# A change to a kernel

A Trainium2 kernel in Tile for eight cores. Each change is traced through the code before it is run; then its result is given, and at the end why.

## The reference

~~~python
import jax, jax.numpy as jnp
from jax import lax
import numpy as np
D_MODEL = 1024
BATCH = 1
SEQ = 512
DEPTH = 1
DEC_BATCH = 1
DEC_SEQ = 1024
PAST_LEN = 128
N_FOURIER_GROUPS = 4
FOURIER_GROUP_DIM = 128
FOURIER_WIDTH = N_FOURIER_GROUPS * FOURIER_GROUP_DIM
N_RET_HEADS = 8
RET_QK_DIM = 64
RET_V_DIM = 128
RET_QK_WIDTH = N_RET_HEADS * RET_QK_DIM
RET_V_WIDTH = N_RET_HEADS * RET_V_DIM
CHUNK = 128
ROPE_THETA = 10000.0
D_FF = 2816
CONV_WIDTH = 3
NORM_EPS = 1e-6
GN_EPS = 1e-5
IN_SPLITS = [FOURIER_WIDTH, RET_QK_WIDTH, RET_QK_WIDTH, RET_V_WIDTH, RET_V_WIDTH, D_MODEL, D_MODEL]
IN_WIDTH = sum(IN_SPLITS)
kernel_name = "hybrid_fnet_retention_convglu_encoder"
def rms_norm(x, g):
    xf = x.astype(jnp.float32)
    y = xf * lax.rsqrt(jnp.mean(xf * xf, axis=-1, keepdims=True) + NORM_EPS)
    return (y * g.astype(jnp.float32)).astype(x.dtype)
def rotary(x):
    s, d = x.shape[1], x.shape[-1]
    inv = ROPE_THETA ** (-jnp.arange(0, d, 2, dtype=jnp.float32) / d)
    ang = jnp.arange(s, dtype=jnp.float32)[:, None] * inv[None, :]
    cos = jnp.cos(ang)[None, :, None, :]
    sin = jnp.sin(ang)[None, :, None, :]
    xf = x.astype(jnp.float32)
    x1, x2 = xf[..., : d // 2], xf[..., d // 2:]
    return jnp.concatenate([x1 * cos - x2 * sin, x1 * sin + x2 * cos], axis=-1)
def fourier_mix(f):
    b, s, _ = f.shape
    fg = f.reshape(b, s, N_FOURIER_GROUPS, FOURIER_GROUP_DIM).astype(jnp.float32)
    y = jnp.fft.fft2(fg, axes=(1, 3), norm="ortho").real
    return y.reshape(b, s, FOURIER_WIDTH).astype(f.dtype)
def retention_direction(q, k, v, log_gamma, include_diag):
    b, s, h, dk = q.shape
    dv = v.shape[-1]
    n_chunks = s // CHUNK
    def chunks(t):
        return t.reshape(b, n_chunks, CHUNK, h, t.shape[-1]).transpose(1, 0, 3, 2, 4)
    qc, kc, vc = chunks(q), chunks(k), chunks(v)
    pos = jnp.arange(CHUNK, dtype=jnp.float32)
    diff = pos[:, None] - pos[None, :]
    mask = (diff >= 0) if include_diag else (diff > 0)
    inner_decay = jnp.where(mask[None], jnp.exp(log_gamma[:, None, None] * jnp.maximum(diff, 0.0)[None]), 0.0)
    q_decay = jnp.exp(log_gamma[:, None] * (pos + 1.0)[None])[..., None]
    k_decay = jnp.exp(log_gamma[:, None] * (CHUNK - 1.0 - pos)[None])[..., None]
    chunk_decay = jnp.exp(log_gamma * CHUNK)[:, None, None]
    def step(state, inp):
        qi, ki, vi = inp
        scores = jnp.einsum('bhqd,bhkd->bhqk', qi, ki) * inner_decay
        o = jnp.einsum('bhqk,bhke->bhqe', scores, vi) + jnp.einsum('bhqd,bhde->bhqe', qi * q_decay, state)
        state = chunk_decay * state + jnp.einsum('bhkd,bhke->bhde', ki * k_decay, vi)
        return state, o
    s0 = jnp.zeros((b, h, dk, dv), jnp.float32)
    _, o = lax.scan(step, s0, (qc, kc, vc))
    return o.transpose(1, 0, 3, 2, 4).reshape(b, s, h, dv)
def bidirectional_retention(q, k, v, g, decay_logit):
    b, s = q.shape[0], q.shape[1]
    log_gamma = jax.nn.log_sigmoid(decay_logit.astype(jnp.float32))
    qr = rotary(q) * (RET_QK_DIM ** -0.5)
    kr = rotary(k)
    vf = v.reshape(b, s, N_RET_HEADS, RET_V_DIM).astype(jnp.float32)
    o_fwd = retention_direction(qr, kr, vf, log_gamma[0], True)
    o_bwd = retention_direction(qr[:, ::-1], kr[:, ::-1], vf[:, ::-1], log_gamma[1], False)[:, ::-1]
    o = o_fwd + o_bwd
    mu = jnp.mean(o, axis=-1, keepdims=True)
    var = jnp.mean(jnp.square(o - mu), axis=-1, keepdims=True)
    o = (o - mu) * lax.rsqrt(var + GN_EPS)
    return o.reshape(b, s, RET_V_WIDTH).astype(v.dtype) * jax.nn.silu(g)
def encoder_layer(x, norm1_g, w_in, w_four_proj, w_ret_proj, w_out, ret_decay_logit,
                  norm2_g, w_up, conv_w, conv_b, w_down):
    b, s, _ = x.shape
    u = rms_norm(x, norm1_g)
    proj = u @ w_in
    f, q, k, v, g_ret, g_a, g_b = jnp.split(proj, list(np.cumsum(IN_SPLITS[:-1])), axis=-1)
    branch_a = fourier_mix(f) @ w_four_proj
    q = q.reshape(b, s, N_RET_HEADS, RET_QK_DIM)
    k = k.reshape(b, s, N_RET_HEADS, RET_QK_DIM)
    branch_b = bidirectional_retention(q, k, v, g_ret, ret_decay_logit) @ w_ret_proj
    merged = jax.nn.sigmoid(g_a) * branch_a + jax.nn.sigmoid(g_b) * branch_b
    x = x + merged @ w_out
    u2 = rms_norm(x, norm2_g)
    h_gate, h_val = jnp.split(u2 @ w_up, 2, axis=-1)
    hp = jnp.pad(h_gate, ((0, 0), (1, 1), (0, 0)))
    h_conv = hp[:, :-2] * conv_w[0] + hp[:, 1:-1] * conv_w[1] + hp[:, 2:] * conv_w[2] + conv_b
    x = x + (jax.nn.gelu(h_conv, approximate=False) * h_val) @ w_down
    return x
def setup_float32(seed: int = 0) -> dict:
    key = jax.random.key(0)
    ks = jax.random.split(key, 16)
    f32 = jnp.float32
    gamma0 = 1.0 - 2.0 ** (-5.0 - np.arange(N_RET_HEADS, dtype=np.float32))
    logit0 = jnp.asarray(np.log(gamma0 / (1.0 - gamma0)).astype(np.float32))
    decay_logit = logit0[None, None, :] + 0.05 * jax.random.normal(ks[7], (DEPTH, 2, N_RET_HEADS), f32)
    return {
        "x_prompt": jax.random.normal(ks[0], (BATCH, SEQ, D_MODEL), f32),
        "x_sample": jax.random.normal(ks[1], (DEC_BATCH, DEC_SEQ, D_MODEL), f32),
        "norm1_g": 1.0 + 0.02 * jax.random.normal(ks[2], (DEPTH, D_MODEL), f32),
        "w_in": jax.random.normal(ks[3], (DEPTH, D_MODEL, IN_WIDTH), f32) * D_MODEL ** -0.5,
        "w_four_proj": jax.random.normal(ks[4], (DEPTH, FOURIER_WIDTH, D_MODEL), f32) * FOURIER_WIDTH ** -0.5,
        "w_ret_proj": jax.random.normal(ks[5], (DEPTH, RET_V_WIDTH, D_MODEL), f32) * RET_V_WIDTH ** -0.5,
        "w_out": jax.random.normal(ks[6], (DEPTH, D_MODEL, D_MODEL), f32) * D_MODEL ** -0.5,
        "ret_decay_logit": decay_logit,
        "norm2_g": 1.0 + 0.02 * jax.random.normal(ks[8], (DEPTH, D_MODEL), f32),
        "w_up": jax.random.normal(ks[9], (DEPTH, D_MODEL, 2 * D_FF), f32) * D_MODEL ** -0.5,
        "conv_w": jax.random.normal(ks[10], (DEPTH, CONV_WIDTH, D_FF), f32) * CONV_WIDTH ** -0.5,
        "conv_b": 0.01 * jax.random.normal(ks[11], (DEPTH, D_FF), f32),
        "w_down": jax.random.normal(ks[12], (DEPTH, D_FF, D_MODEL), f32) * D_FF ** -0.5,
        "final_norm_g": 1.0 + 0.02 * jax.random.normal(ks[13], (D_MODEL,), f32),
    }
def reference_float32(x_prompt, x_sample, norm1_g, w_in, w_four_proj, w_ret_proj, w_out, ret_decay_logit,
              norm2_g, w_up, conv_w, conv_b, w_down, final_norm_g):
    def trunk(x):
        for l in range(DEPTH):
            x = encoder_layer(x, norm1_g[l], w_in[l], w_four_proj[l], w_ret_proj[l], w_out[l],
                              ret_decay_logit[l], norm2_g[l], w_up[l], conv_w[l], conv_b[l], w_down[l])
        return rms_norm(x, final_norm_g)
    y_prompt = trunk(x_prompt)
    y_sample = trunk(x_sample)
    return (y_prompt, y_sample)
_drawn_inputs = setup_float32
def setup_float32(seed=0):
    import zlib
    import numpy as np
    out = dict(_drawn_inputs(seed))
    spreads = {}
    factors = {'norm1_g': 3.409, 'norm2_g': 4.077, 'conv_b': 23.395, 'final_norm_g': 7.509}
    for name, (base, spread) in spreads.items():
        noise = np.random.default_rng([zlib.crc32(name.encode()), seed]).standard_normal(out[name].shape)
        drawn = base * np.exp(spread * noise) if base else spread * noise
        out[name] = __import__('jax').numpy.asarray(drawn.astype(out[name].dtype))
    for name, factor in factors.items():
        out[name] = (out[name] * factor).astype(out[name].dtype)
    return out
def setup_inputs():
    return {k: jnp.asarray(v).astype(jnp.bfloat16) for k, v in setup_float32(0).items()}
def reference(**inputs):
    out = reference_float32(**{k: v.astype(jnp.float32) for k, v in inputs.items()})
    return jax.tree.map(lambda v: v.astype(jnp.bfloat16), out)
~~~

## The kernel

This version passes the check below. Parts that the changes do not touch are left out, as marked.

~~~python
import math
import ml_dtypes
import numpy as np
import concourse.bass as bass
import concourse.tile as tile
from concourse import mybir
from concourse.libnrt import (
    PhysicalAddress,
    get_dma_mask_from_physical,
    logical_to_physical_core_id,
)
BF = mybir.dt.bfloat16
F32 = mybir.dt.float32
I32 = mybir.dt.int32
AF = mybir.ActivationFunctionType
OP = mybir.AluOpType
AX = mybir.AxisListType
NCOL = 1542
PB = 2
SB = 516
XN = 1584
XPB = 16
XSB = 544
def input_shard_spec():
    return {"ret_decay_logit": (None, None, ("core_a", "core_b", "hbm"))}
def _tables():
    t = {}
    inv = 10000.0 ** (-np.arange(0, 64, 2, dtype=np.float64) / 64)
    ang = np.arange(1024)[:, None] * inv[None, :]
    c, s = np.cos(ang), np.sin(ang)
    rope = np.concatenate([c, -s, s], axis=1)
    t["rope"] = rope.reshape(8, 128, 96).transpose(1, 0, 2).astype(ml_dtypes.bfloat16)
    a = 2 * np.pi * ((np.arange(256)[:, None] * np.arange(512)[None, :]) % 512) / 512
    tab = np.stack([np.cos(a), -np.sin(a)], 0).reshape(2, 2, 128, 512)
    t["fs"] = tab.transpose(2, 0, 1, 3).astype(ml_dtypes.bfloat16)
    p1 = 2 * np.pi * np.arange(512) / 1024
    p2 = 2 * np.pi * np.arange(256) / 512
    tw = np.concatenate(
        [np.cos(p1).reshape(4, 128), np.cos(p2).reshape(2, 128), np.sin(p1).reshape(4, 128), np.sin(p2).reshape(2, 128)], 0
    )
    t["tw"] = tw.T.astype(np.float32)
    a = 2 * np.pi * ((np.arange(128)[:, None] * np.arange(128)[None, :]) % 128) / 128
    cc, ss = np.cos(a) / math.sqrt(128), np.sin(a) / math.sqrt(128)
    t["ch"] = np.concatenate(
        [cc[:, 64:65], cc[:, 0:32], 0 * ss[:, 64:65], ss[:, 0:32], cc[:, 32:33], cc[:, 32:64], -ss[:, 32:33], ss[:, 32:64]], 1
    ).astype(ml_dtypes.bfloat16)
    j = np.arange(128)[:, None].astype(np.float64)
    i = np.arange(128)[None, :].astype(np.float64)
    eq = np.where(j < 64, i + 1, 128 - i)
    pos = np.concatenate([eq, np.maximum(i - j, 0), np.maximum(j - i, 0), 127 - j, j], 1)
    t["pos"] = pos.astype(ml_dtypes.bfloat16)
    t["pair4"] = (np.equal.outer(np.arange(128) % 32, np.arange(128) % 32) / 1024).astype(np.float32)
    t["pair"] = (np.equal.outer(np.arange(128) % 64, np.arange(128) % 64) / 1024).astype(np.float32)
    mk = np.zeros((128, 2, 2, 66))
    mk[np.arange(65), 0, 0, np.arange(1, 66)] = 1
    mk[127, 0, 1, 0] = 1
    mk[np.arange(63, 128), 1, 0, np.arange(65)] = 1
    mk[0, 1, 1, 65] = 1
    t["mk"] = mk.reshape(128, 264).astype(ml_dtypes.bfloat16)
    t["id"] = np.eye(128).astype(ml_dtypes.bfloat16)
    return t
def _a2a_masks(src_phys, dst_phys):
    taken = 0
    out = {}
    order = sorted(range(8), key=lambda r: bin(get_dma_mask_from_physical(src_phys, dst_phys[r])).count("1"))
    for r in order:
        free = get_dma_mask_from_physical(src_phys, dst_phys[r]) & ~taken
        es = [e for e in range(16) if free >> e & 1][:2]
        assert len(es) == 2
        m = sum(1 << e for e in es)
        taken |= m
        out[r] = m
    return out
def kernel(tc: tile.TileContext, ins: dict, outs: list) -> None:
    nc = tc.nc
    tabs = {k: nc.inline_tensor(v, name="tab_" + k) for k, v in _tables().items()}
    x_p, x_s = ins["x_prompt"], ins["x_sample"]
    w_in = ins["w_in"]
    with (
        tc.sbuf_pool(name="big", bufs=1) as big,
        tc.psum_pool(name="ps", bufs=1) as ps,
    ):
        A1, A2, BB, CC = 0, 49920, 49920 + 90112, 49920 + 90112 + 49152
        cnt = [0]
        def at(off, shape, dt, name):
            return big.tile(shape, dt, name=name, offset=off)
        class Bump:
            def __init__(self, off, end):
                self.off, self.end = off, end
            def __call__(self, shape, dt, name):
                n = int(np.prod(shape[1:])) * mybir.dt.size(dt)
                n = (n + 31) // 32 * 32
                t = at(self.off, shape, dt, name)
                self.off += n
                assert self.off <= self.end, (name, self.off, self.end)
                return t
        def mm():
            cnt[0] += 1
            return ps.tile([128, 512], F32, name=f"mm{cnt[0]}", tag="mm", bufs=8)
        def tr():
            return mm()[:].bitcast(BF).rearrange("p (a b) -> p a b", b=128)
        c = Bump(CC, CC + 23456)
        ident = c([128, 128], BF, "ident")
        ones = c([128, 128], BF, "ones")
        vecs = c([128, 113], F32, "vecs")
        xo = c([128, 8, 196], BF, "xo")
        uo = c([128, 8, 196], BF, "uo")
        sgr = c([128, 8, 196], BF, "sgr")
        ta = c([128, 8, 196], BF, "ta")
        tb = c([128, 8, 196], BF, "tb")
        yrecv = c([128, 4, 196], BF, "yrecv")
        rrecv = c([128, 8, 196], BF, "rrecv")
        small = c([128, 128], F32, "small")
        onesf = c([128, 128], F32, "onesf")
        mcol = c([128, 1], BF, "mcol")
        nhalf = c([128, 4], F32, "nhalf")
        nexp = c([128, 2], F32, "nexp")
        dg = c([128, 196], BF, "dg")
        lgb = c([128, 2], BF, "lgb")
        xT = at(A1, [128, 8, XN], BF, "xT")
        sq8 = [at(A1 + 25344 + 4096 * i, [128, 8, 256], BF, f"sq8_{i}") for i in range(3)]
        sq4 = [at(A1 + 37632 + 3072 * i, [128, 4, 256], BF, f"sq4_{i}") for i in range(2)]
        sq2 = [at(A1 + 39680 + 3072 * i, [128, 2, 256], BF, f"sq2_{i}") for i in range(2)]
        sqsum = at(A1 + 43776, [128, XN], BF, "sqsum")
        a = Bump(A2, A2 + 90112)
        o_raw = a.off
        a.off += 2048
        wqk = a([128, 8, 128], BF, "wqk")
        wv = a([128, 8, 128], BF, "wv")
        qq = at(o_raw, [128, 12, 128], BF, "qq")
        zk = at(o_raw + 3072, [128, 12, 64], BF, "zk")
        o_t = a.off
        wfT = a([128, 8, 128], BF, "wfT")
        vrows = a([128, 128], BF, "vrows")
        vrows1 = a([128, 128], BF, "vrows1")
        chn = a([128, 66], BF, "chn")
        mk = a([128, 132], BF, "mk")
        kf0 = a([128, 12, 128], BF, "kf0")
        kb0 = a([128, 12, 128], BF, "kb0")
        wall = a([128, 8, 322], BF, "wall")
        fsT = a([128, 2, 2, 512], BF, "fsT")
        lhsC = a([128, 6, 128], BF, "lhsC")
        lhsS = a([128, 6, 128], BF, "lhsS")
        lc2 = a([128, 6, 128], BF, "lc2")
        ls2 = a([128, 6, 128], BF, "ls2")
        ftm = a([128, 3, 4, 66], BF, "ftm")
        rope = a([128, 8, 96], BF, "rope")
        rtmp = [a([128, 4, 128], BF, f"rtmp{i}") for i in range(4)]
        pos = a([128, 386], BF, "pos")
        tw = a([128, 12], F32, "tw")
        rob = a([128, 196], BF, "rob")
        dtm = a([128, 128], F32, "dtm")
        qdec = a([128, 128], BF, "qdec")
        dmat = a([128, 128], BF, "dmat")
        proj = a([128, 12, 322], BF, "proj")
        qkT = a([128, 3, 8, 128], BF, "qkT")
        qfbT = a([128, 12, 128], BF, "qfbT")
        sT = a([128, 12, 128], BF, "sT")
        S = a([128, 12, 128], F32, "S")
        Sb = a([128, 12, 128], BF, "Sb")
        o_osq = a.off
        osq = [a([128, 4, 128], BF, f"osq{i}") for i in range(2)]
        rtok = [a([128, 4, 128], BF, f"rtok{i}") for i in range(2)]
        ybuf = a([64, NCOL], BF, "ybuf")
        o_rbuf = a.off
        rbuf = a([128, NCOL], BF, "rbuf")
        wg = [at(BB + 8192 * i, [128, 8, 512], BF, f"wg{i}") for i in range(6)]
        wfour = at(A1 + 25344, [128, 4, 1024], BF, "wfour")
        wret = at(A1 + 25344 + 8192, [128, 8, 1024], BF, "wret")
        wout = at(A1, [128, 8, 1024], BF, "wout")
        sc = nc.scalar
        sy = nc.sync
        ve = nc.vector
        gp = nc.gpsimd
        pe = nc.tensor
        wz = at(o_osq, [128, 512], BF, "wz")
        ve.memset(ones[:], 1.0)
        ve.memset(wz[:], 0.0)
        gp.dma_start(out=ident[:], in_=tabs["id"][:, :])
        gp.dma_start(out=vrows1[0:8, :], in_=ins["norm1_g"][0].rearrange("(k p) -> k p", p=128))
        gp.dma_start(out=lgb[:], in_=ins["ret_decay_logit"][0].rearrange("a b -> b a").to_broadcast([128, 2]))
        sy.dma_start_transpose(out=xT[:, :, XSB : XSB + 128], in_=x_s[0, 0:128, :])
        gp.memset(nexp[:], math.e)
        gp.memset(S[:, 0, :], 0.0)
        gp.memset(S[:, 8, :], 0.0)
        for lo, hi in ((0, 2), (514, 516), (1540, 1542)):
            gp.memset(ybuf[:, lo:hi], 0.0)
            gp.memset(rbuf[:, lo:hi], 0.0)
        for lo, hi in ((XPB - 2, XPB), (XPB + 512, XPB + 514), (XSB - 2, XSB), (XSB + 1024, XSB + 1026)):
            gp.memset(xT[:, :, lo:hi], 0.0)
        w_k = w_in[0].rearrange("(k p) n -> p k n", p=128)
        gp.memset(mcol[:], 1.0 / 1024)
        gp.memset(nhalf[:], -0.5)
        gp.memset(onesf[:], 1.0)
        ve.memset(vrows[:], 0.0)
        xoff = [XSB + 128 * i for i in range(8)] + [XPB + 128 * i for i in range(4)]
        def xload(i, n=2):
            src = x_s[0, 128 * i : 128 * (i + n), :] if i < 8 else x_p[0, 128 * (i - 8) : 128 * (i - 8 + n), :]
            sy.dma_start_transpose(out=xT[:, :, xoff[i] : xoff[i] + 128 * n], in_=src)
        pa_ = sc.partition_id()
        sc.dma_start(out=wqk[:, :, 0:64], in_=w_k[:, :, bass.ds(pa_ * 64 + 512, 64)])
        sc.dma_start(out=wqk[:, :, 64:128], in_=w_k[:, :, bass.ds(pa_ * 64 + 1024, 64)])
        sc.dma_start(out=wv[:], in_=w_k[:, :, bass.ds(pa_ * 128 + 1536, 128)])
        ps_ = sy.partition_id()
        sy.dma_start(out=chn[:], in_=tabs["ch"][:, bass.ds((ps_ % 2) * 66, 66)])
        xload(1, 1)
        sy.dma_start_transpose(
            out=wfT[:].rearrange("p k d -> p (k d)").unsqueeze(1), in_=w_in[0][:, bass.ds((ps_ // 2) * 128, 128)]
        )
        pid = ve.partition_id()
        xload(2, 1)
        xload(3, 1)
        sy.dma_start(out=pos[:], in_=tabs["pos"][:, :])
        xload(4)
        xload(6)
        sy.dma_start(out=rope[:], in_=tabs["rope"][:, :, :])
        xload(8)
        xload(10)
        sy.dma_start(out=tw[:], in_=tabs["tw"][:, :])
        sy.dma_start(out=mk[:], in_=tabs["mk"][:, bass.ds((ps_ % 2) * 132, 132)])
        def load_wg(i, eng=sy):
            c0 = 2560 + (512 * i + 1024) % 3072
            eng.dma_start(out=wg[i][:], in_=w_k[:, :, c0 : c0 + 512])
        load_wg(0)
        sy.dma_start(out=fsT[:], in_=tabs["fs"][:, :, :, :])
        load_wg(1)
        sy.dma_start(out=vrows[8:16, :], in_=ins["norm2_g"][0].rearrange("(k p) -> k p", p=128))
        sy.dma_start(out=vrows[16:82, :], in_=ins["conv_w"][0].flatten().rearrange("(k p) -> k p", p=128))
        sy.dma_start(out=vrows[82:104, :], in_=ins["conv_b"][0].rearrange("(k p) -> k p", p=128))
        load_wg(2)
        def load_k(w, nm, eng=sy, k0=0, k1=8):
            src = ins[nm][0].rearrange("(k p) n -> p k n", p=128)
            for k in range(k0, k1, 2):
                eng.dma_start(out=w[:, k : k + 2, :], in_=src[:, k : k + 2, :])
        def load_late():
            for i in (3, 4, 5):
                load_wg(i)
            src = ins["w_four_proj"][0].rearrange("(g c) n -> c g n", c=128)
            for p0, r0, n in ((0, 64, 1), (1, 0, 32), (33, 97, 31), (64, 96, 1), (65, 32, 32), (97, 65, 31)):
                sy.dma_start(out=wfour[p0 : p0 + n, :, :], in_=src[r0 : r0 + n, :, :])
            load_k(wret, "w_ret_proj", k1=2)
        def rsq(y, v, eps, eng=ve):
            n = y.shape[-1]
            eng.tensor_scalar(out=y, in0=v, scalar1=eps, scalar2=None, op0=OP.add)
            gp.tensor_tensor(out=y, in0=y, in1=nhalf[0 : y.shape[0], 0:n], op=OP.pow)
        g1 = vecs[:, 104:112]
        g2 = vecs[:, 8:16]
        lgx = small[:, 0:2]
        lab = small[:, 2:4]
        labs = small[:, 12:14]
        lg = small[:, 4:6]
        lgq = small[:, 6:7]
        kd = small[:, 7:9]
        g128 = small[:, 9:10]
        ln8 = vecs[:, 112:113]
        ve.memset(ln8, -math.log(8.0))
        def decay():
            ve.scalar_tensor_tensor(out=labs, in0=lgb[:], scalar=-1.0, in1=lgb[:], op0=OP.mult, op1=OP.min)
            ve.tensor_scalar(out=lgx, in0=lgb[:], scalar1=0.0, scalar2=None, op0=OP.min)
            gp.tensor_tensor(out=lab, in0=nexp[:], in1=labs, op=OP.pow)
            sc.activation(out=lab, in_=lab, func=AF.Ln, bias=1.0)
        def decay_b():
            gp.tensor_tensor(out=lg, in0=lgx, in1=lab, op=OP.subtract)
            gp.tensor_copy(out=lgq[0:64], in_=lg[0:64, 0:1])
            gp.tensor_copy(out=lgq[64:128], in_=lg[64:128, 1:2])
        def decay_tables():
            sc.activation(out=g128, in_=lgq, func=AF.Exp, scale=128.0)
            sc.activation(out=qdec[:], in_=pos[:, 0:128], func=AF.Exp, scale=lgq, bias=ln8)
            ve.tensor_scalar(out=dtm[:], in0=pos[:, 128:256], scalar1=lg[:, 0:1], scalar2=None, op0=OP.mult)
            ve.scalar_tensor_tensor(
                out=dtm[:], in0=pos[:, 256:384], scalar=lg[:, 1:2], in1=dtm[:], op0=OP.mult, op1=OP.add
            )
            sc.activation(out=dmat[:], in_=dtm[:], func=AF.Exp, bias=ln8)
            sc.activation(out=kd[:, 0:1], in_=pos[:, 384:385], func=AF.Exp, scale=lg[:, 0:1])
            sc.activation(out=kd[:, 1:2], in_=pos[:, 385:386], func=AF.Exp, scale=lg[:, 1:2])
        wps = mm()
        def warm(n):
            for _ in range(n):
                pe.matmul(wps[:], lhsT=ones[:], rhs=wz[:], start=True, stop=True)
        vmean = small[:, 16:24]
        wsc = at(o_osq + 1024, [128, 128], BF, "wsc")
        def wall_prep():
            vp = tr()
            pe.transpose(vp[:, 0, 0:8], vrows1[0:8, :], ident[0:8, 0:8])
            ve.tensor_copy(out=g1, in_=vp[:, 0, 0:8])
            gp.tensor_tensor(
                out=wall[:, 4:6, 66:194], in0=wqk[:, 4:6, :], in1=g1[:, 4:6].unsqueeze(2).to_broadcast([128, 2, 128]), op=OP.mult
            )
            for k in range(4):
                ve.tensor_scalar(out=wall[:, k, 66:194], in0=wqk[:, k, :], scalar1=g1[:, k : k + 1], scalar2=None, op0=OP.mult)
            for k in range(6, 8):
                sc.activation(out=wall[:, k, 66:194], in_=wqk[:, k, :], func=AF.Copy, scale=g1[:, k : k + 1])
        def wall_v():
            for k in range(5, 8):
                sc.activation(out=wsc[:], in_=wv[:, k, :], func=AF.Copy, accum_out=vmean[:, k : k + 1])
            ve.tensor_reduce(out=vmean[:, 0:5], in_=wv[:, 0:5, :], axis=AX.X, op=OP.add)
            ve.scalar_tensor_tensor(out=vmean, in0=vmean, scalar=-1.0 / 128, in1=g1, op0=OP.mult, op1=OP.mult)
            for k in range(6):
                (gp if k == 5 else ve).tensor_scalar(
                    out=wall[:, k, 194:322], in0=wv[:, k, :], scalar1=g1[:, k : k + 1], scalar2=vmean[:, k : k + 1],
                    op0=OP.mult, op1=OP.add,
                )
            for k in range(6, 8):
                sc.activation(
                    out=wall[:, k, 194:322], in_=wv[:, k, :], func=AF.Identity, scale=g1[:, k : k + 1], bias=vmean[:, k : k + 1]
                )
        def wall_f():
            wms = []
            for half in range(2):
                wm = mm()
                for k in range(4):
                    pe.matmul(wm[:, 66 * k : 66 * (k + 1)], lhsT=wfT[:, 4 * half + k, :], rhs=chn[:], start=True, stop=True)
                wms.append(wm)
            for half in range(2):
                ve.tensor_tensor(
                    out=wall[:, 4 * half : 4 * half + 4, 0:66],
                    in0=wms[half][:, 0:264].rearrange("p (k n) -> p k n", k=4),
                    in1=g1[:, 4 * half : 4 * half + 4].unsqueeze(2).to_broadcast([128, 4, 66]),
                    op=OP.mult,
                )
        def vecs_prep():
            vp = tr()
            pe.transpose(vp[:, 0, :], vrows[:], ident[:])
            ve.tensor_copy(out=vecs[:, 0:104], in_=vp[:, 0, 0:104])
        rs_s = small[:, 24:34]
        rs_p = small[:, 34:40]
        rcol = [25 + t for t in range(8)] + [35 + t for t in range(4)]
        scr = iter(range(48, 120, 4))
        coff = [SB + 128 * i for i in range(8)] + [PB + 128 * i for i in range(4)]
        def sqa(j, eng):
            o = xoff[2 * j]
            xs = xT[:, :, o : o + 256]
            if eng is sc:
                sc.activation(out=sq8[j % 3][:], in_=xs, func=AF.Square)
            else:
                eng.tensor_tensor(out=sq8[j % 3][:], in0=xs, in1=xs, op=OP.mult)
        def sqh(*js):
            for j in js:
                ve.tensor_tensor(out=sq4[j % 2][:], in0=sq8[j % 3][:, 0:4, :], in1=sq8[j % 3][:, 4:8, :], op=OP.add)
            for j in js:
                ve.tensor_tensor(out=sq2[j % 2][:], in0=sq4[j % 2][:, 0:2, :], in1=sq4[j % 2][:, 2:4, :], op=OP.add)
            for j in js:
                o = xoff[2 * j]
                ve.tensor_tensor(out=sqsum[:, o : o + 256], in0=sq2[j % 2][:, 0, :], in1=sq2[j % 2][:, 1, :], op=OP.add)
        def rst_mm(lo):
            q = mm()
            for t in range(lo, lo + 4):
                pe.matmul(q[:, t - lo : t - lo + 1], lhsT=sqsum[:, xoff[t] : xoff[t] + 128], rhs=mcol[:], start=True, stop=True)
            y = small[:, rcol[lo] : rcol[lo] + 4]
            ve.tensor_scalar(out=y, in0=q[:, 0:4], scalar1=1e-6, scalar2=None, op0=OP.add)
        def rst_pow(lo):
            y = small[:, rcol[lo] : rcol[lo] + 4]
            gp.tensor_tensor(out=y, in0=y, in1=nhalf[:], op=OP.pow)
        def rst(lo):
            rst_mm(lo)
            rst_pow(lo)
        pps = {}
        def pmm(t, ks=range(8), c0=0, c1=322):
            if t not in pps:
                pps[t] = mm()
            p = pps[t]
            for k in ks:
                pe.matmul(
                    p[:, c0:c1], lhsT=xT[:, k, xoff[t] : xoff[t] + 128], rhs=wall[:, k, c0:c1], start=k == 0, stop=k == 7
                )
        def pev(t):
            sc.activation(out=proj[:, t, :], in_=pps[t][:, 0:322], func=AF.Copy, scale=small[:, rcol[t] : rcol[t] + 1])
        rcnt = [0]
        def ropes(t0, c0):
            a_, b_ = rtmp[2 * (rcnt[0] % 2)], rtmp[2 * (rcnt[0] % 2) + 1]
            rcnt[0] += 1
            src = proj[:, t0 : t0 + 4, 66:194].rearrange("p t (b d) -> p t b d", b=4)
            b4 = b_[:].rearrange("p t (b d) -> p t b d", b=4)
            def half(h):
                return lambda: ve.tensor_tensor(
                    out=b4[:, :, h::2, :], in0=src[:, :, 1 - h :: 2, :],
                    in1=rope[:, c0 : c0 + 4, 32 + 32 * h : 64 + 32 * h].unsqueeze(2).to_broadcast([128, 4, 2, 32]), op=OP.mult,
                )
            def add(o, lo, en):
                return lambda: en.tensor_tensor(out=o, in0=a_[:, :, lo : lo + 64], in1=b_[:, :, lo : lo + 64], op=OP.add)
            return [
                lambda: ve.tensor_tensor(
                    out=a_[:].rearrange("p t (b d) -> p t b d", b=4), in0=src,
                    in1=rope[:, c0 : c0 + 4, 0:32].unsqueeze(2).to_broadcast([128, 4, 4, 32]), op=OP.mult,
                ),
                half(0),
                half(1),
                add(zk[:, t0 : t0 + 4, :], 64, ve),
                add(qq[:, t0 : t0 + 4, 0:64], 0, ve),
                add(qq[:, t0 : t0 + 4, 64:128], 0, gp),
            ]
        def run(fs):
            for f_ in fs:
                f_()
        def kfb(t0, en, which=None):
            for d in (0, 1) if which is None else (which,):
                o = (kf0, kb0)[d][:, t0 : t0 + 4, 64 * d : 64 * d + 64]
                en.tensor_scalar(out=o, in0=zk[:, t0 : t0 + 4, :], scalar1=kd[:, d : d + 1], scalar2=None, op0=OP.mult)
        def ret_tp(t0):
            p = tr()
            for i in range(4):
                pe.transpose(p[:, i, :], qq[:, t0 + i, :], ident[:])
            for i in range(2):
                pe.transpose(p[:, 4 + i, :], zk[:, t0 + 2 * i : t0 + 2 * i + 2, :].rearrange("p a b -> p (a b)"), ident[:])
            g = t0 // 4
            sc.activation(out=qkT[:, g, 0:6, :], in_=p[:, 0:6, :], func=AF.Copy)
        def ret_qfb(t0):
            ve.tensor_tensor(
                out=qfbT[:, t0 : t0 + 4, :], in0=qkT[:, t0 // 4, 0:4, :],
                in1=qdec[:].unsqueeze(1).to_broadcast([128, 4, 128]), op=OP.mult,
            )
        def ret_sc(t0):
            g = t0 // 4
            ss = [mm(), mm()]
            for i in range(4):
                h = slice(64 * (i % 2), 64 * (i % 2) + 64)
                pe.matmul(
                    ss[i % 2][:, 128 * (i // 2) : 128 * (i // 2 + 1)],
                    lhsT=qkT[h, g, 4 + i // 2, :], rhs=qkT[h, g, i, :], start=True, stop=True,
# ... lines 420 to 426 left out
        def ret_kv(t0, n):
            kvs = kv_ps[t0] = []
            for g in range(n // 4):
                p = mm()
                for i in range(4):
                    t, u = t0 + 4 * g + i, t0 + n - 1 - (4 * g + i)
                    if 4 * g + i == n - 1:
                        break
                    sl = p[:, 128 * i : 128 * (i + 1)]
                    pe.matmul(sl[0:64], lhsT=kf0[:, t, 0:64], rhs=proj[:, t, 194:322], start=True, stop=True)
                    pe.matmul(sl[64:128], lhsT=kb0[:, u, 64:128], rhs=proj[:, u, 194:322], start=True, stop=True)
                kvs.append(p)
        def ret_state(t0, i):
            ve.scalar_tensor_tensor(
                out=S[:, t0 + i + 1, :], in0=S[:, t0 + i, :], scalar=g128,
                in1=kv_ps[t0][i // 4][:, 128 * (i % 4) : 128 * (i % 4 + 1)], op0=OP.mult, op1=OP.add,
            )
        def ret_sb(t0, n):
            ve.tensor_copy(out=Sb[0:64, t0 : t0 + n, :], in_=S[0:64, t0 : t0 + n, :])
            sc.activation(out=Sb[64:128, t0 : t0 + n, :], in_=S[64:128, t0 : t0 + n, :][:, ::-1, :], func=AF.Copy)
# ... lines 447 to 462 left out
        def ret_back(t0, u):
            p = tr()
            for i in range(4):
                pe.transpose(p[:, i, :], rtok[u][:, i, :], ident[:])
            sc.activation(
                out=rbuf[:, coff[t0] : coff[t0] + 512], in_=p[:, 0:4, :].rearrange("p t n -> p (t n)"), func=AF.Copy, scale=0.5
            )
        def fourier_pre(t0, n, l0, en):
# ... lines 471 to 476 left out
            def part(ap, c0):
                return ap[:, :, c0 + 2 : c0 + 33][:, :, ::-1]
            fs = []
            E = lambda **kw: fs.append(lambda: en.tensor_tensor(**kw))
# ... lines 481 to 484 left out
            E(out=o, in0=f0, in1=f1, op=OP.subtract)
            E(out=m1, in0=o, in1=tw[:, l0 : l0 + h].unsqueeze(2).to_broadcast([128, h, 66]), op=OP.mult)
            E(out=m2, in0=o, in1=tw[:, 6 + l0 : 6 + l0 + h].unsqueeze(2).to_broadcast([128, h, 66]), op=OP.mult)
            E(out=lc[:, :, 64:97], in0=m1[:, :, 0:33], in1=m2[:, :, 33:66], op=OP.subtract)
            E(out=lc[:, :, 97:128], in0=part(m1, 0), in1=part(m2, 33), op=OP.add)
# ... lines 490 to 495 left out
        def fourier_mm(n, l0, s0):
# ... lines 497 to 499 left out
            N = 32 * n
# ... lines 501 to 515 left out
        def tok_rstd(sq, y):
            q = mm()
            n = len(sq)
            for e, (lo, hi) in enumerate(((0, 128), (128, 196))):
                for k in range(n):
                    pe.matmul(q[0 : hi - lo, e : e + 1], lhsT=sq[k][:, lo:hi], rhs=mcol[:], start=k == 0, stop=k == n - 1)
            ve.tensor_scalar(out=y[:, 0:1], in0=q[:, 0:1], scalar1=1e-6, scalar2=None, op0=OP.add)
            ve.tensor_scalar(out=y[0:68, 1:2], in0=q[0:68, 1:2], scalar1=1e-6, scalar2=None, op0=OP.add)
            gp.tensor_tensor(out=y, in0=y, in1=nhalf[:, 0:2], op=OP.pow)
        def bcast(y, diag):
            ve.tensor_scalar(out=diag[:, 0:128], in0=ident[:], scalar1=y[:, 0:1], scalar2=None, op0=OP.mult)
            ve.tensor_scalar(out=diag[0:68, 128:196], in0=ident[0:68, 0:68], scalar1=y[0:68, 1:2], scalar2=None, op0=OP.mult)
            q = mm()
            pe.matmul(q[:, 0:128], lhsT=ones[:], rhs=diag[:, 0:128], start=True, stop=True)
            pe.matmul(q[:, 128:196], lhsT=ones[0:68, :], rhs=diag[0:68, 128:196], start=True, stop=True)
            return q
        WS, WP = slice(66, 196), slice(0, 66)
        own = small[:, 120:125]
        def own_xo_s():
            ve.tensor_copy(out=xo[:, :, WS], in_=xT[:, :, bass.ds(pid * 128 + XSB - 1, 130)])
            gp.tensor_tensor(out=uo[:, :, WS], in0=xo[:, :, WS], in1=g1.unsqueeze(2).to_broadcast([128, 8, 130]), op=OP.mult)
        def own_xo_p():
            ve.tensor_copy(out=xo[:, :, WP], in_=xT[:, :, bass.ds(pid * 64 + XPB - 1, 66)])
            gp.tensor_tensor(out=uo[:, :, WP], in0=xo[:, :, WP], in1=g1.unsqueeze(2).to_broadcast([128, 8, 66]), op=OP.mult)
        def own_bc(w):
            q = mm()
            pe.matmul(q[:, 0 : w.stop - w.start], lhsT=ones[:], rhs=dg[:, w], start=True, stop=True)
            sc.activation(out=rob[:, w], in_=q[:, 0 : w.stop - w.start], func=AF.Copy)
        def own_dg_s():
            ve.tensor_copy(out=own[:, 0:3], in_=rs_s[:, bass.ds(pid, 3)])
            for lo, hi, i, e in ((67, 195, 1, slice(0, 128)), (66, 67, 0, slice(127, 128)), (195, 196, 2, slice(0, 1))):
                ve.tensor_scalar(out=dg[:, lo:hi], in0=ident[:, e], scalar1=own[:, i : i + 1], scalar2=None, op0=OP.mult)
        def own_dg_p():
            ve.tensor_copy(out=own[:, 3:4], in_=rs_p[:, bass.ds(pid // 2 + 1, 1)])
            ve.tensor_copy(out=own[:, 4:5], in_=rs_p[:, bass.ds(pid // 2 + (pid % 2) * 2, 1)])
            ve.tensor_scalar(out=dg[:, WP], in0=mk[:, 0:66], scalar1=own[:, 3:4], scalar2=None, op0=OP.mult)
            ve.scalar_tensor_tensor(out=dg[:, WP], in0=mk[:, 66:132], scalar=own[:, 4:5], in1=dg[:, WP], op0=OP.mult, op1=OP.add)
        def own_uo(w):
            n = w.stop - w.start
            ve.tensor_tensor(out=uo[:, :, w], in0=uo[:, :, w], in1=rob[:, w].unsqueeze(1).to_broadcast([128, 8, n]), op=OP.mult)
        gps = {}
        def gate_mm(m, w, es=(0, 1)):
            p = gps.setdefault(m, None) or mm()
            gps[m] = p
            for e in es:
                mt = m + e
                for k in range(8):
                    pe.matmul(
                        p[:, 196 * e + w.start : 196 * e + w.stop],
                        lhsT=wg[mt // 4][:, k, 128 * (mt % 4) : 128 * (mt % 4 + 1)],
                        rhs=uo[:, k, w], start=k == 0, stop=k == 7,
                    )
        def gate(m, w=slice(0, 196), es=(0, 1)):
            gate_mm(m, w, es)
            p = gps[m]
            dst_t = (ta, tb, sgr)[m // 8]
            j = m % 8
            p3 = p[:, 0:392].rearrange("p (e n) -> p e n", e=2)
            sc.activation(out=dst_t[:, j : j + 2, :], in_=p3, func=AF.Tanh, scale=0.5)
            if m >= 16:
                ve.scalar_tensor_tensor(
                    out=sgr[:, j : j + 2, :], in0=sgr[:, j : j + 2, :], scalar=1.0, in1=p3, op0=OP.add, op1=OP.mult
                )
        ET = mybir.EngineType
# ... lines 580 to 702 left out
                        def dst(ap):
                            return bass.Dst(ap, rid=pa.rid, pnc=pa.pnc, write_sem=cc.sems[0].sem)
# ... lines 705 to 720 left out
        with tc.manual_schedule(engines={ET.SP}):
            wu = []
            wu_k = ins["w_up"][0].rearrange("(k p) n -> p k n", p=128)
            for i in range(11):
# ... lines 725 to 727 left out
                for t, c0 in ((g, 256 * i), (v, 2816 + 256 * i)):
                    for k in (0, 4):
                        sy.dma_start(out=t[:, k : k + 4, :], in_=wu_k[:, k : k + 4, c0 : c0 + 256])
                wu.append((g, v))
        for m in range(14, 24, 2):
# ... lines 733 to 748 left out
        NB = (512, 256, 256, 256, 256)
# ... lines 750 to 769 left out
        for i in range(11):
            sy.dma_start(out=wd[i][:], in_=wd_k[:, 2 * i : 2 * i + 2, :])
        fg = ins["final_norm_g"].rearrange("(h n) -> h n", h=2)
        for h in range(2):
            sy.dma_start(out=fing[64 * h : 64 * h + 64, :], in_=fg[h : h + 1, :].to_broadcast([64, 512]))
        sy.dma_start(out=pair[:], in_=tabs["pair"][:, :])
        sy.dma_start(out=pair4[:], in_=tabs["pair4"][:, :])
        fg = ins["final_norm_g"].rearrange("(h n) -> h n", h=4)
        for h in range(4):
            sy.dma_start(out=fing4[32 * h : 32 * h + 32, :], in_=fg[h : h + 1, :].to_broadcast([32, 256]))
        outb = [b([128, n], BF, f"outb{i}") for i, n in enumerate(NB)]
        zb = [b([128, 512], F32, f"zb{i}") for i in range(2)]
# ... lines 782 to 787 left out
        def up_mm(i):
            g, v = wu[i // 2]
            cs = slice(128 * (i % 2), 128 * (i % 2) + 128)
            p = mm()
            for k in range(8):
                pe.matmul(p[:, 0:196], lhsT=g[:, k, cs], rhs=uo[:, k, :], start=k == 0, stop=k == 7)
            for k in range(8):
                pe.matmul(p[:, 196:390], lhsT=v[:, k, cs], rhs=uo[:, k, 1:195], start=k == 0, stop=k == 7)
            return p[:, 0:196], p[:, 196:390]
        def up_post(i, pg, pv):
            hg, hc, ge = hgs[i % 3], hcs[i % 3], ges[i % 3]
            def cw(j):
                return vecs[:, 16 + 22 * j + i : 17 + 22 * j + i]
            ve.tensor_tensor(out=hg[:], in0=pg, in1=r2b[:], op=OP.mult)
            sc.activation(out=hc[:], in_=hg[:, 1:195], func=AF.Identity, scale=cw(1), bias=vecs[:, 82 + i : 83 + i])
            ve.scalar_tensor_tensor(out=hc[:], in0=hg[:, 0:194], scalar=cw(0), in1=hc[:], op0=OP.mult, op1=OP.add)
            ve.scalar_tensor_tensor(out=hc[:], in0=hg[:, 2:196], scalar=cw(2), in1=hc[:], op0=OP.mult, op1=OP.add)
            sc.activation(out=ge[:], in_=hc[:], func=AF.Gelu)
            gp.tensor_tensor(out=ge[:], in0=ge[:], in1=r2b[:, 1:195], op=OP.mult)
            ve.tensor_tensor(out=hT[:, i, :], in0=ge[:], in1=pv, op=OP.mult)
# ... lines 808 to 828 left out
        def down_mm(bi, ks):
            T, G, h0, _, _ = blocks[bi]
            N = 1024 // G
# ... lines 832 to 848 left out
        def down_post(bi):
            T, G, h0, oi, row = blocks[bi]
            N = 1024 // G
# ... lines 852 to 891 left out
            if G == 2:
                sy.dma_start(out=outs[oi][0].rearrange("(a p) c -> p a c", p=128), in_=rv[:])
            else:
                ov = outs[oi][0].rearrange("(a r t) c -> a r t c", a=2, r=4)
                for a_ in range(2):
                    sy.dma_start(out=ov[a_, :, row : row + T, :], in_=rv[:, a_, :])
        with tc.collective(replica_groups=[list(range(8))], shared_outs=[rv[:] for rv in recv], sems=6) as gc:
            ko = range(22)
# ... lines 900 to 909 left out
~~~

## The check

Each version is built for the chip and then run in the instruction-level simulator with its race detector on. The run must end, and the outputs must be finite and agree with the reference within bounds. A version can fail by a data race, a semaphore race, a deadlock, NaN or inf, wrong values, a read of memory that it has not written, or a refusal by the build. The simulator fills memory that was never written with NaN and refuses most reads of bytes that still belong to an earlier tile. Tile gives a tile its slot at its first write; tiles of one tag take their slots in the order in which the code first writes them, while other ready work may be reordered; a deadlock over slots is found when the kernel is built.

## Change 1, to the kernel above

~~~diff
--- before.py
+++ after.py
@@ -38,7 +38,7 @@
     tw = np.concatenate(
         [np.cos(p1).reshape(4, 128), np.cos(p2).reshape(2, 128), np.sin(p1).reshape(4, 128), np.sin(p2).reshape(2, 128)], 0
     )
-    t["tw"] = tw.T.astype(np.float32)
+    t["tw"] = np.ascontiguousarray(tw.T).astype(np.float32)
     a = 2 * np.pi * ((np.arange(128)[:, None] * np.arange(128)[None, :]) % 128) / 128
     cc, ss = np.cos(a) / math.sqrt(128), np.sin(a) / math.sqrt(128)
     t["ch"] = np.concatenate(
@@ -48,7 +48,7 @@
     i = np.arange(128)[None, :].astype(np.float64)
     eq = np.where(j < 64, i + 1, 128 - i)
     pos = np.concatenate([eq, np.maximum(i - j, 0), np.maximum(j - i, 0), 127 - j, j], 1)
-    t["pos"] = pos.astype(ml_dtypes.bfloat16)
+    t["pos"] = np.concatenate([pos.astype(ml_dtypes.bfloat16), t.pop("tw").view(ml_dtypes.bfloat16)], 1)
     t["pair4"] = (np.equal.outer(np.arange(128) % 32, np.arange(128) % 32) / 1024).astype(np.float32)
     t["pair"] = (np.equal.outer(np.arange(128) % 64, np.arange(128) % 64) / 1024).astype(np.float32)
     mk = np.zeros((128, 2, 2, 66))
@@ -146,8 +146,8 @@
         ftm = a([128, 3, 4, 66], BF, "ftm")
         rope = a([128, 8, 96], BF, "rope")
         rtmp = [a([128, 4, 128], BF, f"rtmp{i}") for i in range(4)]
-        pos = a([128, 386], BF, "pos")
-        tw = a([128, 12], F32, "tw")
+        pos = a([128, 410], BF, "pos")
+        tw = pos[:, 386:410].bitcast(F32)
         rob = a([128, 196], BF, "rob")
         dtm = a([128, 128], F32, "dtm")
         qdec = a([128, 128], BF, "qdec")
@@ -216,7 +216,6 @@
         sy.dma_start(out=rope[:], in_=tabs["rope"][:, :, :])
         xload(8)
         xload(10)
-        sy.dma_start(out=tw[:], in_=tabs["tw"][:, :])
         sy.dma_start(out=mk[:], in_=tabs["mk"][:, bass.ds((ps_ % 2) * 132, 132)])
         def load_wg(i, eng=sy):
             c0 = 2560 + (512 * i + 1024) % 3072
~~~

### Trace

1. The diff, hunk by hunk.
 - `t["tw"]`: the transposed table is made contiguous before the float32 cast.
 - `t["pos"]`: the bf16 table gains the bytes of `tw` as extra columns, and `t.pop("tw")` removes the separate table.
 - `pos` grows from 386 to 410 bf16 columns, and `tw` becomes `pos[:, 386:410].bitcast(F32)`, an access pattern in place of a tile.
 - The DMA `sy.dma_start(out=tw[:], in_=tabs["tw"][:, :])` is removed.

2. Table shapes. `p1` has 512 entries reshaped (4,128), `p2` has 256 reshaped (2,128); cos and sin of both give 4+2+4+2 = 12 rows, so `tw.T` is [128,12] float64. Does the view work? A plain `tw.T.astype(np.float32)` keeps Fortran order, and a view to a smaller itemsize needs a contiguous last axis. `np.ascontiguousarray(tw.T)` is C ordered, and `astype` keeps that order. The view gives [128,24] in ml_dtypes.bfloat16, a 2-byte type, and 48 bytes a row are kept.

3. Concatenation. `pos` columns: eq 128, two 128-wide differences, and `127 - j`, `j` one column each: 386. Is `eq` [128,128]? `np.where(j < 64, i + 1, 128 - i)` broadcasts to it. The sum is 386+24 = 410, matching the tile. Both parts have one dtype, so concatenation copies bits without conversion. Some halves of float32 words may look like bf16 NaN or odd values; only a numeric conversion would harm them, and a concatenation of equal dtypes makes none.

4. `t.pop("tw")` runs while the dict is being built, before `tabs = {k: nc.inline_tensor(...)}`. The key was set a few lines above. The only printed reader of `tabs["tw"]` is the removed DMA. No KeyError follows from the printed lines.

5. Load. `sy.dma_start(out=pos[:], in_=tabs["pos"][:, :])` covers [128,410] on both sides, bf16 to bf16, so no cast is asked of the SP queue, where the Trainium skill's DMA page keeps casts for GpSimd. Row bytes are 820 in DRAM and contiguous. The bits of `tw` arrive as they stand.

6. Alignment of the float32 view. Column 386 starts at byte 772 = 4·193. `Bump` rounds each allocation to 32 bytes and the base offsets are multiples of 32, so the tile starts at a multiple of 32 and the view at a multiple of 4, as the Trainium skill's SBUF page requires for fp32. Width 24 bf16 becomes 12 fp32, an even count. The row pitch of 820 bytes is also 4·205, so a flat reinterpretation of partition step 410 to 205 is exact; with 409 it would not be.

7. Space. Before: pos 772 rounds to 800, tw 48 rounds to 64, in all 864. After: 820 rounds to 832. The bump shrinks by 32 bytes, so every later buffer in that region moves down 32. Does anything depend on the absolute place? `wz` and `wsc` use `o_osq`, taken after the shift, and `o_rbuf` is taken likewise. All remain 32-byte aligned, and the assert against `A2 + 90112` loosens. Late buffers that overlay this region are partly unseen; those printed use captured offsets.

8. Readers of `tw`. `fourier_pre` uses `tw[:, l0 : l0 + h].unsqueeze(2).to_broadcast([128, h, 66])` and `tw[:, 6 + l0 : 6 + l0 + h]`. With `l0` 0 and `h` 4, columns 0:4 and 6:10; with `l0` 4 and `h` 2, columns 4:6 and 10:12. All are inside 12. Is slicing an access pattern accepted? `tr()` does `mm()[:].bitcast(BF).rearrange(...)` and its result is sliced as `vp[:, 0, 0:8]`, so an AP after bitcast slices. `g1 = vecs[:, 104:112]` is an AP on which `unsqueeze(2).to_broadcast` is used.

9. Early binding: `tw` is formed before `pos` is written. Is an AP made before the first write usable? `g1` is formed before `vecs` is written, though after the placement line, and `vmean` likewise. `pos` is an `offset=` tile. The AP refers to the same tile, so the tracker sees the write of `pos` before the reads of `tw`, which start later in `fourier_pre`.

10. Readers of `pos`: 0:128, 128:256, 256:384, 384:385, 385:386. None touches 386 onward, so no float32 half is read as bf16. With the removed DMA no other consumer loses its wait: the reads of `tw` now wait on `pos`, loaded earlier on the same queue.

11. Weighing. The riskiest new access is the float32 view at byte 772; it closes on `pos = a([128, 410], BF, "pos")` with 772 and 820 both multiples of 4, and the table bytes close on the contiguous view. The forecast is a pass, with small residue in unseen lines and in the bitcast of a column slice.

Verdict before the run: it passes the check (chance of passing: 91 in 100).

### Result

The version produced NaN or inf.

~~~text
concourse.bass_interp.WorkerFailure: Worker process crashed during simulation: 1 (exit code 1), 2 (exit code 1), 3 (exit code 1), 4 (exit code 1), 5 (exit code 1), 6 (exit code 1), 7 (exit code 1), 8 (exit code 1)
Worker 1 raised bass_rust.NonfiniteError: tab_pos has 16 nan elements, 0.03048780487804878%
(The other workers' errors are in this exception's `raised`, and on stderr.)
~~~

## Trying a fix

Worker 1 reports 16 NaN elements in `tab_pos`, and 16 / (128 · 410) is its 0.03048780487804878%. The `t["pos"]` line of the change types all 410 columns as bfloat16. The 24 added columns are halves of the 128 · 12 float32 words of `tw`. A high half is finite, because sines and cosines are at most 1 in size. A low half is mantissa bits, and reads as bf16 NaN where its bits 7 to 14 are all ones and bits 0 to 6 are not all zero. Step 3 saw such patterns but looked only for a conversion, whereas the simulator checks values under the table's dtype. The repair can give the shared table a dtype in which every word is finite: float32, with the `pos` tile viewed alike in its load. A float32 table alone would ask the SP queue for a cast.

~~~diff
--- before.py
+++ after.py
@@ -49,5 +49,5 @@
     eq = np.where(j < 64, i + 1, 128 - i)
     pos = np.concatenate([eq, np.maximum(i - j, 0), np.maximum(j - i, 0), 127 - j, j], 1)
-    t["pos"] = np.concatenate([pos.astype(ml_dtypes.bfloat16), t.pop("tw").view(ml_dtypes.bfloat16)], 1)
+    t["pos"] = np.concatenate([np.ascontiguousarray(pos.astype(ml_dtypes.bfloat16)).view(np.float32), t.pop("tw")], 1)
     t["pair4"] = (np.equal.outer(np.arange(128) % 32, np.arange(128) % 32) / 1024).astype(np.float32)
     t["pair"] = (np.equal.outer(np.arange(128) % 64, np.arange(128) % 64) / 1024).astype(np.float32)
@@ -211,5 +211,5 @@
         xload(2, 1)
         xload(3, 1)
-        sy.dma_start(out=pos[:], in_=tabs["pos"][:, :])
+        sy.dma_start(out=pos[:].bitcast(F32), in_=tabs["pos"][:, :])
         xload(4)
         xload(6)
~~~

The 386 bf16 columns form 193 float32 words whose high halves are finite integers, so no word is NaN or inf; with 12 words of `tw` the width is 205 on both sides of the load, 820 bytes a row as before. Some words are subnormal, such as a zero above 127 in columns 384 and 385, and a copy of equal dtypes should keep their bits. The risk left is that subnormal handling and the whole-tile bitcast as a DMA destination. Chance of passing: 92 in 100.

The patched version passed the check.

The run confirms that the table and its load pass as float32; it was not run on a chip. The patch only quiets the check: the same 820 bytes a row reach `pos`, and every reader takes the same views. It gives up no overlap and no part of the change, since one table and one DMA remain. The printed lines show no other float32 table packed under a bf16 dtype.

## Why change 1 failed

The rule is the check's own: the simulator judges a DMA's source in the dtype of the view through which it is read, and the load reads `tabs["pos"][:, :]` as bf16 with no bitcast, although no printed compute instruction reads the added columns as bf16. Before the change `tw` was a float32 table of its own and `pos` held only finite bf16 values, so each was judged as the numbers it holds. On a chip the equal-dtype copy would move the bits and `tw` would read correct float32, so only the checker objects.

The trace in hindsight. Step 3 went wrong. It wrote "Some halves of float32 words may look like bf16 NaN or odd values; only a numeric conversion would harm them", and so met the cause and closed it on arithmetic alone. It assumed that the check looks only at values some instruction computes with, although the check lists "NaN or inf" as a failure apart from "wrong values". Step 5, "The bits of `tw` arrive as they stand", is true of the copy and does not answer that question. Step 10 concludes that "no float32 half is read as bf16"; this holds for the readers of the `pos` tile, but the load itself takes the whole table as bf16.

The printed code was enough to find the NaNs. `_tables()` is pure numpy with fixed arguments, so they could be counted: among 1536 low halves about one pattern in 256 has a full exponent, six on average. The `p2` values repeat `p1` values, so the hits come in groups, and only the count itself settles it. Step 11 then named the alignment of the view as the riskiest access, when the load's bf16 read of the packed table was. The patched version changes the dtype of that read and leaves the view at byte 772 as it was.

The deciding counts of steps 3, 6 and 7 hold: 386 + 24 = 410, byte 772, 820 bytes a row, 32 bytes saved in the bump.

To carry over. When float32 data is packed into a constant table that is read as bf16, count the low halves that form bf16 NaN or inf patterns, because the simulator judges what a DMA reads in the dtype of the view it reads through. Packing finite bf16 pairs under a float32 dtype leaves exponents that come from finite values.
